# A change to a kernel

A Trainium2 kernel in Tile. Each change is traced through the code before it is run; then its result is given, and at the end why.

## The inputs

From the reference program:

~~~python
D_MODEL = 1024
BATCH = 1
SEQ = 512
DEPTH = 2
N_MIXERS = 3
POOL_WINDOWS = (2, 4, 8, 16)
POOL_GROUPS = len(POOL_WINDOWS)
POOL_GROUP_DIM = D_MODEL // POOL_GROUPS
SGU_CHUNK = 128
SGU_WIDTH = D_MODEL
SGU_HEAD_DIM = 128
SGU_HEADS = SGU_WIDTH // SGU_HEAD_DIM
MLA_HEADS = 16
MLA_Q_LORA = 256
MLA_KV_LORA = 128
MLA_NOPE = 128
MLA_ROPE = 64
MLA_V = 128
ROPE_THETA = 10000.0
Q_BLOCK = 128
D_FF = 4 * D_MODEL
RMS_EPS = 1e-6
LN_EPS = 1e-5
MAX_POS_OFFSET = 4096
N_POOL_LAYERS = len(range(0, DEPTH, N_MIXERS))
N_SGU_LAYERS = len(range(1, DEPTH, N_MIXERS))
N_MLA_LAYERS = len(range(2, DEPTH, N_MIXERS))
kernel_name = 'hybrid_pool_sgu_mla_decoder'
~~~

The reference program's inputs, by name, type and shape:

~~~text
x: float32 [1, 512, 1024]
c: float32 [1, 1024]
positions: int32 [1, 512]
ada_w: float32 [2, 1024, 6144]
ada_b: float32 [2, 6144]
norm_mix_g: float32 [2, 1024]
norm_mlp_g: float32 [2, 1024]
pool_w: float32 [1, 4, 256, 256]
pool_scale: float32 [1, 1024]
sgu_w_in: float32 [1, 1024, 2048]
sgu_ln_g: float32 [1, 1024]
sgu_ln_b: float32 [1, 1024]
sgu_w_s: float32 [1, 8, 128, 128]
sgu_b_s: float32 [1, 8, 128]
sgu_w_out: float32 [1, 1024, 1024]
mla_w_dq_dkv: float32 [0, 1024, 448]
mla_q_norm_g: float32 [0, 256]
mla_kv_norm_g: float32 [0, 128]
mla_w_uq: float32 [0, 256, 3072]
mla_w_ukv: float32 [0, 128, 4096]
mla_w_o: float32 [0, 2048, 1024]
mlp_w1: float32 [2, 1024, 4096]
mlp_w2: float32 [2, 4096, 1024]
final_g: float32 [1024]
~~~

## The kernel

This version passes the check below. Parts that the changes do not touch are left out, as marked.

~~~python
from contextlib import ExitStack
import concourse.bass as bass
import concourse.tile as tile
from concourse import mybir
from concourse._compat import with_exitstack
F32 = mybir.dt.float32
F32R = mybir.dt.float32r
AF = mybir.ActivationFunctionType
ALU = mybir.AluOpType
PSUM = bass.MemoryType.PSUM
PE = mybir.EngineType.PE
P = 128
D = 1024
S = 512
KD = D // P
NT = S // P
HEADS = 8
RMS_EPS = 1e-6
LN_EPS = 1e-5
SWEEP = 7
LATE = 5
LINE = 128
SHIFT = {"o": 64, "q": 0, "g": 0}
BASE = 32
V_C, V_ADAB, V_MIX, V_MLP, V_N = 0, 8, 104, 120, 136
def c_sc(n, k):
    return 24 * n + 2 * k
def c_sh(n, k):
    return 24 * n + 2 * k + 1
def c_g(n, k):
    return 24 * n + 16 + k
LOADS = """
# ... lines 33 to 35 left out
WORK = """
    cab edge sq0 rowc sq2 sq3 sq1V rms m20 m22 rowp m21 m23 gt11 fin2 bandr gm2 win2 we2 gt10 pd2 win1 m12
    pr2 win3 m10 gc1 m11 bc1 ad21 m13 gm0 ad20 sm23 fin1 m33 we1 pd1 win0 m01 sm22 m02 m00 m03 pr1 ad10
    fin0 pd0 m32 gm3 m30 we0 pr0 m31 fin3 sm10 pd3 ad11 we3 sm21 sm11 hi0 pr3 sm20 ad00 sm13 sm12 sm01
    ad01 sm02 sm03 n00 tn2 sm00 tn0 ad30 s3 ad31 n01 sm30 sm31 sm33 sm32 td2 tot td0 tn3 nf0 n21 n11 tn1
    diag td3 td1 lo0
"""
GM = [0, 2, 3]
GT = [1]
BUSY = {"rowc": 10, "gm2": 7, "win2": 3, "gm3": 2, "rb": 2, "sweep": 4}
EARLY = 2
COLUMNS = (0, 1, 2, 3, 5, 9, 12, 14, 17, 21, 25, 29, 34, 38, 42, 46, 57, 58, 58, 59, 59, 60, 60, 61)
A_PARTS = (6, 8, 10, 15)
@with_exitstack
def decoder_kernel(ctx: ExitStack, tc: tile.TileContext, xtok, vecs, rows, fgrow, ada0, adag, ada1, pool_w, w1s, w1, w1f, w1b, w2, w2e, w_v, w_u, w_o, wsT, lnp, bs, out):
    nc = tc.nc
    V, A, G, T = nc.vector, nc.scalar, nc.gpsimd, nc.tensor
    ctx.enter_context(tc.manual_schedule(engines={PE}))
    big = ctx.enter_context(tc.tile_pool(name="big", bufs=1))
    w4 = ctx.enter_context(tc.tile_pool(name="w4", bufs=3))
    wts = ctx.enter_context(tc.tile_pool(name="wts", bufs=5))
    cp = ctx.enter_context(tc.tile_pool(name="cp", bufs=1))
    sm = ctx.enter_context(tc.tile_pool(name="sm", bufs=3))
    ps = ctx.enter_context(tc.tile_pool(name="ps", bufs=4, space=PSUM))
    xz = ctx.enter_context(tc.tile_pool(name="xz", bufs=4, space=PSUM))
    ALL = slice(None)
    tok = [slice(P * t, P * t + P) for t in range(NT)]
    def shift(pool, words):
        if words % LINE:
            pool.tile([P, words % LINE], F32, name="shift", tag=f"shift{len(shifts)}", bufs=1)
            shifts.append(words)
    shifts = []
    def f32(t):
        return t.bitcast(F32)
    def bank(name, pool=None):
        pool = pool or ps
        return pool.tile([P, S], F32, name=name, tag="mm" if pool is ps else "xz")
    vec = cp.tile([P, V_N], F32, name="vec")
    nc.sync.dma_start(vec, vecs)
    ones = cp.tile([P, P], F32, name="ones")
    V.memset(ones, 1.0)
    mhalf = cp.tile([P, 4], F32, name="mhalf")
    G.memset(mhalf, -0.5)
    ident = cp.tile([P, P], F32, name="ident")
    G.memset(ident, 0.0)
    G.affine_select(out=ident, in_=ident, compare_op=ALU.not_equal, fill=1.0, base=0, pattern=[[-1, P]], channel_multiplier=1)
    mods = [cp.tile([P, 48], F32, name=f"mods{i}") for i in range(2)]
    scl = [[cp.tile([P, KD], F32, name=f"scl{i}{n}") for n in range(2)] for i in range(2)]
    GAP = 16
    shift(big, BASE - GAP)
    def hparts(gap):
        t = big.tile([P, 2 * KD * S + GAP], F32R, name="hb", tag="hb")
        return t[:, GAP - gap : GAP - gap + 2 * KD * S].rearrange("p (h k s) -> p h k s", h=2, k=KD)
    h_ = [hparts(GAP)]
    shift(big, LINE - GAP)
    x_ = [big.tile([P, 2, D], F32, name=f"x{h}", tag=f"x{h}") for h in range(2)]
    shift(big, GAP)
    cb = big.tile([P, D], F32, name="cb")
    gb_ = [big.tile([P, D], F32, name="gb", tag="gb")]
    def X(t):
        return x_[t // 2][:, t % 2]
    def H(k, c):
        return h_[0][:, 0, k, c], h_[0][:, 1, k, c]
    shift(sm, 64)
    def mod(i, c):
        return mods[i][:, c : c + 1]
    def raw4(src):
        r = w4.tile([P, D], F32, name="raw", tag="w4")
        nc.sync.dma_start(r, src)
        return r
    def wtile(tag, dt=F32R):
        return wts.tile([P, D], dt, name=tag, tag=tag)
    def wpair():
        return wtile("wh"), wtile("wl")
    latest = [None]
    def split(r, n=1):
        h, l = wpair()
        latest[0] = h
        for q in range(n):
            c = slice(D // n * q, D // n * (q + 1))
            A.activation(h[:, c], r[:, c], AF.Copy)
            V.tensor_tensor(l[:, c], r[:, c], f32(h[:, c]), ALU.subtract)
        return h, l
    def cut(hl_, *ix):
        return hl_[0][ix], hl_[1][ix]
    def mm3(o, w, m, first, last, two=None, **kw):
        (wh, wl), (mh, ml) = w, m
        T.matmul(o, wl, mh, start=first, stop=False, **kw)
        T.matmul(o, wh, ml, start=False, stop=False, **kw)
        for c in (slice(0, two), slice(two, None)) if two else (ALL,):
            T.matmul(o[:, c], wh, mh[:, c], start=False, stop=last and c.stop is None, **kw)
    def finish_mods(i, b, pm):
        V.tensor_tensor(mods[i][:, 2 * b : 2 * b + 2], pm, vec[:, V_ADAB + 48 * i + 2 * b : V_ADAB + 48 * i + 2 * b + 2], ALU.add)
        n, q = divmod(b, 12)
        if q < 8:
            g0 = (V_MIX, V_MLP)[n] + 8 * i + q
            V.scalar_tensor_tensor(scl[i][n][:, q : q + 1], mod(i, 2 * b), 1.0, vec[:, g0 : g0 + 1], ALU.add, ALU.mult)
    pmv = {}
    def ada_load(src, get):
        r = get()
        nc.sync.dma_start(r, src)
        return r
    def ada_tile(i, t, r, late=False):
        b, j = divmod(t, 2)
        if j == 0:
            pmv[i, b] = sm.tile([P, 2], F32, name="pmv", tag="pmv")
        if late:
            A.activation(pmv[i, b][:, j : j + 1], f32(latest[0])[:, 0:1], AF.Copy)
        V.scalar_tensor_tensor(r, r, 1.0, cb, ALU.mult, ALU.mult, accum_out=pmv[i, b][:, j : j + 1])
        if j == 1:
            finish_mods(i, b, pmv.pop((i, b)))
    def get_gb():
        return big.tile([P, D], F32, name="ada", tag="gb")
    def late_gb():
        r = get_gb()
        A.activation(r[:, 0:1], f32(latest[0])[:, 0:1], AF.Copy)
        return r
    def get4():
        return w4.tile([P, D], F32, name="ada", tag="w4")
    h32, xd = [], []
    dram = ctx.enter_context(tc.tile_pool(name="dram", bufs=1, space=bass.MemoryType.DRAM))
    def spill(h, queue=G):
        xd.append(dram.tile([P, 2, D], F32, name=f"xd{h}{len(h32)}"))
        queue.dma_start(xd[h], x_[h])
    def spread_cols(cols, name):
        po = bank("pb")[0:KD, 0:P]
        T.transpose(po, cols, ident)
        r = sm.tile([KD, P], F32, name="line", tag="line", bufs=1)
        A.activation(r, po, AF.Copy)
        line = dram.tile([KD, P], F32, name=name)
        G.dma_start(line, r)
        gb_[0] = big.tile([P, D], F32, name="gb", tag="gb")
        G.dma_start(gb_[0], line.rearrange("(o k) p -> o (k p)", o=1).to_broadcast([P, D]))
    def power(v, n):
        r = sm.tile([P, n], F32, name="rr", tag=f"rr{n}")
        G.tensor_tensor(r, v, mhalf[:, 0:n], ALU.pow)
        return r
    def rsqrt(src, mul, eps, n):
        v = sm.tile([P, n], F32, name="rv", tag=f"rv{n}")
        V.tensor_scalar(v, src, mul, eps, ALU.mult, ALU.add)
        return power(v, n)
    with (
        tc.tile_pool(name="st", bufs=1) as st,
        tc.tile_pool(name="st2", bufs=2) as st2,
        tc.manual_schedule(engines={mybir.EngineType.DVE, mybir.EngineType.Activation, mybir.EngineType.SP}),
    ):
        row = st.tile([P, D], F32, name="row")
        for r in range(3):
            (nc.sync, nc.scalar)[r > 0].dma_start(row[32 * r : 32 * r + 1], rows[r : r + 1])
        W = P + 16
        band = st.tile([P, 2, 4, W], F32, name="band")
# ... lines 187 to 193 left out
        edge = st.tile([P, 16], F32, name="edge")
        for t in range(16):
            V.memset(edge[:, t : t + 1], 1.0 / (t + 1))
        def edges():
            for g in range(4):
                win = 2 << g
                m = band[:, 0, g, : win - 1]
                V.scalar_tensor_tensor(m, edge[:, : win - 1], float(win), m, ALU.mult, ALU.mult)
            m = band.rearrange("p n g w -> p (n g) w")[:, :, 0:P]
            V.tensor_tensor(m, m, ident.unsqueeze(1).to_broadcast([P, 8, P]), ALU.subtract)
        ss = cp.tile([P, NT], F32, name="ss")
        sqs = {e: st.tile([P, D], F32, name=f"sq{j}") for j, e in enumerate((V, A))}
        def squares(out, t, c, on):
            j = sqs[on][:, 0 : c.stop - c.start]
            if on is A:
                A.activation(j, X(t)[:, c], AF.Square, scale=D**-0.5, accum_out=out)
            else:
                V.scalar_tensor_tensor(j, X(t)[:, c], 1.0 / D, X(t)[:, c], ALU.mult, ALU.mult, accum_out=out)
        ca = st.tile([P, KD], F32, name="ca")
        A.activation(ca, vec[:, V_C : V_C + KD], AF.Silu)
        cab = st.tile([P, KD, P], F32, name="cab")
        psb = st.tile([P, D], F32, name="psb")
        def busy(name, o, what=None):
            what = cab.rearrange("p k c -> p (k c)") if what is None else what
            n = min(256, what.shape[-1])
            for _ in range(BUSY.get(name, 0)):
                T.matmul(o[:, 0:n], ones, what[:, 0:n], start=True, stop=True)
        def spread_row(o, r, f):
            for n in range(2):
                pc = bank("pc")
                if (r, n) == (0, 0):
                    busy("rowc", pc, ones)
                T.matmul(pc, ones[32 * r : 32 * r + 1, :], row[32 * r : 32 * r + 1, S * n : S * n + S], start=True, stop=True)
                A.activation(o[:, S * n : S * n + S], pc, f)
        bandr = st.tile([P, NT, 4, W], F32, name="bandr")
        rt = []
        def rms():
            v0 = sm.tile([P, NT], F32, name="rv4", tag="rv4")
            V.tensor_scalar(v0, ss, RMS_EPS, None, ALU.add)
            rt.append(power(v0, NT))
        def bands():
            for t in range(NT):
                A.activation(bandr[:, t], band[:, 1 if t else 0], AF.Copy, scale=rt[0][:, t : t + 1])
        slots = [(w4, "w4")] * 3 + [(wts, "wh"), (wts, "wl")] * 5
        tiles, taken, nslot = {}, {tag: [] for tag in ("w4", "wh", "wl")}, [0]
        queue = LOADS.split()
        pw = st.tile([P, KD, 256], F32, name="pw")
        def places(name):
            kind = name.rstrip("0123456789")
            if kind == "n" and int(name[1]) > 1:
                return slots[0:1]
            return [slots[(nslot[0] + j) % len(slots)] for j in range({"ag": 2, "m": 1, "gt": 1, "n": 1}.get(kind, 0))]
        def load(name):
            kind, d = name.rstrip("0123456789"), [int(c) for c in name if c.isdigit()]
            for j, (pool, tag) in enumerate(places(name)):
                r = pool.tile([P, D], F32, name="ada", tag=tag) if pool is w4 else wtile(tag, F32)
                src = {"ag": lambda g: adag[GM.index(g), j], "m": lambda g, q: ada0[4 * g + q], "gt": lambda g, q: ada0[32 + 2 * GT.index(g) + q], "n": lambda k, q: ada0[16 + 2 * k + q]}[kind]
                nc.sync.dma_start(r, src(*d))
                tiles[name, j] = r, tag, len(taken[tag])
# ... lines 253 to 262 left out
        def loads():
            def free(pool, tag):
                bufs = 3 if pool is w4 else 5
                return len(taken[tag]) < bufs or taken[tag][-bufs]
            while queue and all(free(*at) for at in places(queue[0])):
                load(queue.pop(0))
        def take(name, j=0):
            r, tag, n = tiles.pop((name, j))
            taken[tag][n] = True
            return r
        def column(name, out):
            r = take(name)
            V.scalar_tensor_tensor(r, r, 1.0, cb, ALU.mult, ALU.mult, accum_out=out)
        b0 = st.tile([P, KD], F32, name="b0")
        pm4 = [sm.tile([P, 4], F32, name="pm4", tag=f"pm4{g}", bufs=1) for g in range(4)]
        pmg = [sm.tile([P, 2], F32, name="pmg", tag=f"pmg{g}", bufs=1) for g in range(4)]
        def m(g, j):
            column(f"m{g}{j}", pm4[g][:, j : j + 1])
        def fin(g):
            win = 2 << g
            c, k = slice(4 * g, 4 * g + 4), slice(2 * g, 2 * g + 2)
            V.tensor_tensor(mods[0][:, c], pm4[g], vec[:, V_ADAB + c.start : V_ADAB + c.stop], ALU.add)
            V.scalar_tensor_tensor(scl[0][0][:, k], mods[0][:, c.start : c.stop : 2], 1.0, vec[:, V_MIX + k.start : V_MIX + k.stop], ALU.add, ALU.mult)
            sh = mods[0][:, c.start + 1 : c.stop : 2]
            V.scalar_tensor_tensor(b0[:, k], sh, win * (1.0 / win), sh, ALU.mult, ALU.subtract)
        pgs, dgs = {}, {}
        def gm(g):
            po = pgs[g] = bank("pg", xz)[:, 0:256]
            busy(f"gm{g}", po)
            for j in range(2):
                r = take(f"ag{g}", j).rearrange("p (k c) -> p k c", k=4)
                for k in range(4):
                    T.matmul(po, cab[:, 4 * j + k], r[:, k], start=(j + k == 0), stop=False)
            T.matmul(po, ones[32:33, :], row[32:33, 256 * g : 256 * g + 256], start=False, stop=True)
        def gt(g, j):
            column(f"gt{g}{j}", pmg[g][:, j : j + 1])
        def gc(g):
            pm = pmg[g]
            dg = dgs[g] = st2.tile([P, 2, P], F32, name="dgg", tag="dgg")
            V.tensor_tensor(pm, pm, vec[:, V_ADAB + c_g(0, 2 * g) : V_ADAB + c_g(0, 2 * g) + 2], ALU.add)
            for j in range(2):
                A.activation(dg[:, j], ident, AF.Copy, scale=pm[:, j : j + 1])
        def bc(g):
            pgs[g] = bank("pg", xz)[:, 0:256]
            T.matmul(pgs[g], ones, dgs.pop(g), start=True, stop=True)
        def we(g):
            gp = st2.tile([P, 256], F32, name="gp", tag="gp")
            V.tensor_tensor(gp, pgs.pop(g), psb[:, 256 * g : 256 * g + 256], ALU.mult)
            c = slice(2 * g, 2 * g + 2)
            V.tensor_tensor(pw[:, c], pw[:, c], gp.unsqueeze(1).to_broadcast([P, 2, 256]), ALU.mult)
        pqs, pds, pos = {}, {}, {}
        def windows(g):
            for k in (2 * g, 2 * g + 1):
                po = pqs[k] = bank("pq")
                if k % 2 == 0:
                    busy(f"win{g}", po)
                for t in range(NT):
                    n = P if t == NT - 1 else W
                    T.matmul(po[:, P * t : P * t + n], X(t)[:, P * k : P * k + P], bandr[:, t, g, 0:n], start=(t == 0), stop=(t == NT - 1), skip_group_check=True)
        def pooled(g):
            for k in (2 * g, 2 * g + 1):
                pds[k] = st2.tile([P, S], F32, name="pd", tag=f"pd{k % 2}")
                A.activation(pds[k], pqs.pop(k), AF.Identity, bias=b0[:, k : k + 1], scale=scl[0][0][:, k : k + 1])
        def product(g):
            for h in range(2):
                po = pos[g, h] = bank("po", xz).rearrange("p (t c) -> p t c", t=2)
                for q in range(2):
                    t = 2 * h + q
                    for j in range(2):
                        T.matmul(po[:, q], pds[2 * g + j][:, P * t : P * t + P], pw[:, 2 * g + j], start=(j == 0), stop=(j == 1))
        xf = st.tile([P, KD, S], F32, name="xf")
        ssg = st.tile([P, NT, 4], F32, name="ssg")
        def add(g, h):
            c = slice(256 * g, 256 * g + 256)
            V.tensor_tensor(x_[h][:, :, c], x_[h][:, :, c], pos.pop((g, h)), ALU.add)
        def sums_of(g, t, on=A):
            squares(ssg[:, t, g : g + 1], t, slice(256 * g, 256 * g + 256), on)
        pxs = {}
        def turn(g):
            for k in (2 * g, 2 * g + 1):
                pxs[k] = bank("px")
            for h in range(2):
                for k in (2 * g, 2 * g + 1):
                    for t in (2 * h, 2 * h + 1):
                        T.transpose(pxs[k][:, P * t : P * t + P], X(t)[:, P * k : P * k + P], ident)
        def turned(g):
            for k in (2 * g, 2 * g + 1):
                A.activation(xf[:, k], pxs.pop(k), AF.Copy)
        wk = {}
        pm2 = {}
        def n_(k, j):
            if k not in pm2:
                pm2[k] = sm.tile([P, 2], F32, name="pm2", tag="pmv")
            column(f"n{k}{j}", pm2[k][:, j : j + 1])
        def n_fin(k):
            for q in range(2):
                c, b = c_sc(1, k) + q, V_ADAB + c_sc(1, k) + q
                A.activation(mod(0, c), pm2[k][:, q : q + 1], AF.Identity, bias=vec[:, b : b + 1])
            g = vec[:, V_MLP + k : V_MLP + k + 1]
            A.activation(scl[0][1][:, k : k + 1], mod(0, c_sc(1, k)), AF.Identity, scale=g, bias=g)
        def sweep_load(k):
            r = st2.tile([P, D], F32, name="raw", tag="raw")
            nc.sync.dma_start(r[:, 0 : P * SWEEP], w1s[k])
            wk[k] = [r[:, 0 : P * SWEEP]]
        def sweep_hi(k):
            wk[k] += [t[:, LINE - GAP : LINE - GAP + P * SWEEP] for t in wpair()]
            A.activation(wk[k][1], wk[k][0], AF.Copy)
        def sweep_lo(k):
            V.tensor_tensor(wk[k][2], wk[k][0], f32(wk[k][1]), ALU.subtract)
        s3 = sm.tile([P, NT], F32, name="s3", tag="s3", bufs=1)
        diag = st.tile([P, NT, P], F32, name="diag")
        ht, rbs = {}, []
        def sum3():
            V.tensor_reduce(s3, ssg[:, :, 0:3], mybir.AxisListType.X, ALU.add)
            V.tensor_scalar(s3, s3, RMS_EPS, None, ALU.add)
        def tot():
            V.tensor_tensor(s3, s3, ssg[:, :, 3], ALU.add)
            rt.append(power(s3, NT))
        def spread_norms():
            rbs.append(bank("rb", xz))
            busy("rb", rbs[0])
            for t in range(NT):
                r = rt[1][:, t : t + 1]
                if t % 2:
                    V.tensor_scalar(diag[:, t], ident, r, None, ALU.mult)
                else:
                    A.activation(diag[:, t], ident, AF.Copy, scale=r)
                T.matmul(rbs[0][:, tok[t]], ones, diag[:, t], start=True, stop=True)
        def norm_hi(k):
            t = ht[k] = st2.tile([P, S], F32, name="ht", tag="ht")
            V.scalar_tensor_tensor(t, xf[:, k], scl[0][1][:, k : k + 1], rbs[0], ALU.mult, ALU.mult)
            A.activation(H(k, ALL)[0], t, AF.Identity, bias=mod(0, c_sh(1, k)))
        def norm_lo(k):
            h, l = H(k, ALL)
            V.scalar_tensor_tensor(l, ht.pop(k), mod(0, c_sh(1, k)), f32(h), ALU.add, ALU.subtract)
        work = dict(
            rowc=lambda: spread_row(cb, 0, AF.Silu),
            rowp=lambda: spread_row(psb, 2, AF.Copy),
            cab=lambda: V.tensor_copy(cab, ca.unsqueeze(2).to_broadcast([P, KD, P])),
            sq=lambda t, on=A: squares(ss[:, t : t + 1], t, slice(0, D), on),
            sm=sums_of, rms=rms, edge=edges, bandr=bands, m=m, n=n_, nf=n_fin, fin=fin, gm=gm, gt=gt, gc=gc, bc=bc, we=we,
            win=windows, pd=pooled, pr=product, ad=add, tn=turn, td=turned, s=lambda _: sum3(), tot=tot,
            diag=spread_norms, hi=sweep_hi, lo=sweep_lo,
        )
        loads()
        for op in WORK.split():
# ... lines 409 to 411 left out
            loads()
        sweep = [bank("po", xz) for _ in range(SWEEP - 4)] + [bank("po") for _ in range(4)]
        busy("sweep", sweep[0])
        for k in range(KD):
            norm_hi(k)
            if k + 1 < KD:
                queue += [n for n in (f"n{k + 1}0", f"raw{k + 1}", f"n{k + 1}1") if n not in LOADS]
                loads()
                if f"n{k + 1}0" not in WORK:
                    n_(k + 1, 0)
                norm_lo(k)
                sweep_hi(k + 1)
                if f"n{k + 1}1" not in WORK:
                    n_(k + 1, 1)
                n_fin(k + 1)
                sweep_lo(k + 1)
            else:
                norm_lo(k)
            (xh, xl), (wh, wl) = H(k, ALL), wk[k][1:]
            fs = [slice(P * f, P * f + P) for f in range(SWEEP)]
            for f in range(EARLY):
                T.matmul(sweep[f], wl[:, fs[f]], xh, start=(k == 0), stop=False)
                T.matmul(sweep[f], wh[:, fs[f]], xh, start=False, stop=False)
            for f in range(EARLY):
                T.matmul(sweep[f], wh[:, fs[f]], xl, start=False, stop=(k == KD - 1))
            for f in range(EARLY, SWEEP):
                two = S // 2 if (k, f) == (KD - 1, SWEEP - 1) else None
                mm3(sweep[f], ((wh[:, fs[f]], wl[:, fs[f]])), (xh, xl), k == 0, k == KD - 1, two)
        for h in range(2):
            spill(h, nc.scalar)
    vy = ctx.enter_context(tc.tile_pool(name="vy", bufs=1))
    def ytile(name):
        return vy.tile([P, NT, D], F32, name=name, tag="y")
    ORDER = (1, 5, 6, 3, 7, 2, 4)
    IN_X = (1, 6, 7, 4)
    CHAIN = {5: (0, 1), 6: (1, 1), 4: (1, 0)}
    def parts(o, a):
        A.activation(o[0], a, AF.Copy)
        V.tensor_tensor(o[1], a, f32(o[0]), ALU.subtract)
    FROM = (2, 1)
    def mlp(i, first, extra, last, ending):
        with (
            tc.tile_pool(name="gq", bufs=3) as gq,
            tc.tile_pool(name="su", bufs=1) as su,
            tc.tile_pool(name="pad0", bufs=1) as pad0,
            tc.tile_pool(name="op", bufs=2) as op,
            tc.tile_pool(name="pad1", bufs=1) as pad1,
            tc.tile_pool(name="w2p", bufs=3) as w2p,
            tc.tile_pool(name="hx", bufs=1) as hx,
        ):
# ... lines 462 to 464 left out
            def y(t, dh):
                if not y_:
                    y_.append(ytile("y"))
                return y_[0][:, t, S * dh : S * dh + S]
            def square(t):
                A.activation(t, t, AF.Square)
            def new_g(c, j):
                g[c, j] = gq.tile([P, 4, S], F32, name="g", tag="g")
            def put(f, po):
                c, q = divmod(f, 8)
                j, p = divmod(q, 4)
                if p == 0:
                    new_g(c, j)
                t = g[c, j][:, p]
                A.activation(t, po, AF.Relu)
                square(t)
            def quad(c, r, j):
                return g[c, j].rearrange("p a (h r t) -> p a h r t", h=2, r=2)[:, :, :, r]
            def f_prep(u):
                c, f = u
                return split(raw4(w1[8 * c + f] if i == 0 else w1f[8 * c + f]))
            def f_run(u, w):
                c, f = u
                po = bank("po")
                wv = w[0].rearrange("p (k c) -> p k c", k=KD), w[1].rearrange("p (k c) -> p k c", k=KD)
                n = 256
                for t in range(0, S, n):
                    for k in range(KD):
                        mm3(po[:, t : t + n], cut(wv, ALL, k), H(k, slice(t, t + n)), k == 0, k == KD - 1)
                put(8 * c + f, po)
            sums_a = {}
            def a_parts(step):
                blocks = [[H(slice(4 * j, 4 * j + 4), slice(256 * r, 256 * r + 256)) for j in range(2)] for r in range(2)]
                def operand(pool, tag):
                    o = pool.tile([P, 2, 4, 256], F32R, name="as", tag=tag)
                    return o[:, 0], o[:, 1]
                def difference(p, q):
                    t, u = (r.rearrange("p (k c) -> p k c", k=4) for r in (get_gb(), get4()))
                    for n, o in enumerate((t, u)):
                        V.tensor_tensor(o, f32(p[n]), f32(q[n]), ALU.subtract)
                    V.tensor_tensor(t, t, u, ALU.add)
                    return t
                if step == 0:
                    sums_a.update({1: blocks[0][0], 2: blocks[0][1], 4: blocks[1][1]})
                    shift(hx, LINE - GAP)
                    m, o = 5, operand(hx, "hx")
                    sums_a["t"] = difference(blocks[1][0], blocks[1][1])
                elif step < 3:
                    m, o = (6, operand(big, "x0")) if step == 1 else (3, operand(big, "x1"))
                    for q in range(2):
                        V.tensor_tensor(sums_a["t"], sums_a["t"], f32(blocks[0][step - 1][q]), ALU.subtract if step == 1 else ALU.add)
                else:
                    m, o = 7, blocks[1][0]
                    sums_a["t"] = difference(blocks[0][0], blocks[1][0])
                parts(o, sums_a["t"] if step < 2 else sums_a.pop("t"))
                sums_a[m] = o
            def a_sums(step):
                def a(r, j):
                    return h32[0][:, 4 * j : 4 * j + 4, 256 * r : 256 * r + 256]
                def operand(pool, tag):
                    t = pool.tile([P, 2, 4, 256], F32R, name="as", tag=tag)
                    return t[:, 0], t[:, 1]
                def minus(o, p, q):
                    V.tensor_tensor(o, p, q, ALU.subtract)
                first, half = slice(0, 256), slice(256, 512)
                if step == 0:
                    sums_a.update({1: H(slice(0, 4), first), 2: H(slice(4, 8), first), 4: H(slice(4, 8), half)})
                    shift(hx, LINE - GAP)
                    minus(a(1, 1), a(1, 0), a(1, 1))
                    m, o = 5, operand(hx, "hx")
                elif step == 1:
                    minus(a(1, 1), a(1, 1), a(0, 0))
                    m, o = 6, operand(big, "x0")
                elif step == 2:
                    minus(a(0, 0), a(0, 0), a(1, 0))
                    V.tensor_tensor(a(1, 1), a(1, 1), a(0, 1), ALU.add)
                    m, o = 3, operand(big, "x1")
                else:
                    m, o = 7, H(slice(0, 4), half)
                parts(o, a(0, 0) if m == 7 else a(1, 1))
                sums_a[m] = o
            blks = {}
            def quad_at(c, j):
                return 2 * (c - FROM[i]) + j + i * 2 * (4 - FROM[0])
            def blk(c, j, r, n):
                if (c, j, r, n) not in blks:
                    blks[c, j, r, n] = raw4(w1b[quad_at(c, j), r, n])
                return blks[c, j, r, n]
            def s_prep(u):
                c, j, m = u
                def b(r, n):
                    return blk(c, j, r, n)
                def add(o, r, n):
                    G.dma_start(o, w1b[quad_at(c, j), r, n], accum_op=ALU.add)
# ... lines 559 to 568 left out
                more = {1: (c, j, 0, 1), 5: (c, j, 1, 1), 3: (c, j, 1, 0), 7: (*nxt, 0, 0), 2: (*nxt, 0, 1), 4: (*nxt, 1, 1)}.get(m)
                if more and more[0] < 4:
                    blk(*more)
                return w
            XS, ZS = [], []
            def s_run(u, w):
# ... lines 575 to 581 left out
                po = banks[0].rearrange("p (a t) -> p a t", a=2)
                wv = w[0].rearrange("p (k c) -> p k c", k=4), w[1].rearrange("p (k c) -> p k c", k=4)
                for f in range(2):
                    for k in range(4):
                        mm3(po[:, f], cut(wv, ALL, k, slice(P * f, P * f + P)), cut(sums_a[m], ALL, k), start and f + k == 0, stop and f + k == 4, skip_group_check=True)
                def block(r, n):
                    return g[c, j][:, 2 * n : 2 * n + 2, 256 * r : 256 * r + 256]
# ... lines 589 to 601 left out
            held = {}
            def by_dma(c):
                return (i, c) != (0, 0)
            def b_of(c, r, n, chain=False):
                kw = dict(name="bt", tag="bt", bufs=1) if chain else dict(name="b", tag="b", bufs=2)
                t = w2p.tile([P, 4, S], F32, **kw)
                nc.sync.dma_start(t, w2[i, c, r, n])
                return t
            def b_add(t, c, r, n):
                G.dma_start(t, w2[i, c, r, n], accum_op=ALU.add)
            def p_prep(u):
                c, m = u
                B = held
                def s_tile(name):
                    return su.tile([P, 4, 2, P], F32, name=name, tag=name)
                if m == 1:
                    wb = B["t"] = b_of(c, 0, 0, True)
                    a = quad(c, 0, 0)
                elif m == 5:
                    wb = B["t"]
                    if not by_dma(c):
                        B["b12"] = b_of(c, 0, 1)
                        V.tensor_tensor(wb, wb, B["b12"], ALU.add)
                    a = B["s"] = s_tile("s")
                    V.tensor_tensor(a, quad(c, 1, 0), quad(c, 1, 1), ALU.subtract)
                elif m == 6:
                    wb = B["t"]
                    if not by_dma(c):
                        B["b22"] = b_of(c, 1, 1)
                        V.tensor_tensor(wb, wb, B["b22"], ALU.add)
                    a = B["s"]
                    V.tensor_tensor(a, a, quad(c, 0, 0), ALU.subtract)
                    B["u"] = s_tile("u")
                    V.tensor_tensor(B["u"], quad(c, 0, 0), quad(c, 1, 0), ALU.subtract)
                elif m == 3:
                    if by_dma(c):
                        wb = b_of(c, 1, 1)
                        B["b12"] = b_of(c, 0, 1)
                    else:
                        wb = B.pop("b22")
                    a = B.pop("s")
                    V.tensor_tensor(a, quad(c, 0, 1), a, ALU.add)
                elif m == 7:
                    wb = B.pop("b12")
                    a = B.pop("u")
                elif m == 2:
                    wb = b_of(c, 1, 0)
                    a = quad(c, 0, 1)
                else:
                    wb = B.pop("t")
                    a = quad(c, 1, 1)
                oh = op.tile([P, 4, 2, P], F32R, name="oh", tag="oh")
                ol = op.tile([P, 4, 2, P], F32R, name="ol", tag="ol")
                parts((oh, ol), a)
                w = [split(wb[:, 2 * q : 2 * q + 2].rearrange("p a b -> p (a b)")) for q in range(2)]
                nxt = {1: 5, 5: 6, 6: 4}.get(m)
                if nxt == 4 or nxt and by_dma(c):
                    b_add(wb, c, *CHAIN[nxt])
                if m == 3:
                    b_add(B["b12"], c, 1, 1)
                return (oh, ol), w
            narrow = [False]
            XB, ZB = {}, {}
            TAKES = {1: (0, 0), 5: (1, 1), 6: (0, 1), 3: (0, 1), 7: (1, 1), 2: (0, 0), 4: (1, 0)}
            seen = set()
            def fold(t, dh):
                c = slice(S * dh, S * dh + S)
                V.tensor_tensor(y(t, dh), y(t, dh), gb_[0][:, c], ALU.mult)
                V.tensor_tensor(X(t)[:, c], X(t)[:, c], y(t, dh), ALU.add)
            def p_run(u, ready):
# ... lines 672 to 679 left out
                for p in range(4):
                    wv = cut(w[p // 2], ALL, slice(S * (p % 2), S * (p % 2) + S))
                    for hf in halves:
                        two = S // 2 if narrow[0] and p == 3 and hf else None
                        mm3(banks[hf], cut(o, ALL, p, hf), wv, start and p == 0, stop and p == 3, two, skip_group_check=True)
                minus = m in (6, 7)
                for hf in halves:
# ... lines 687 to 695 left out
            def q_prep(u):
# ... lines 697 to 701 left out
                if t < 2:
                    oh = op.tile([P, KD, P], F32R, name="qh", tag="oh")
                    ol = op.tile([P, KD, P], F32R, name="ql", tag="ol")
                else:
                    o = w2p.tile([P, 2, KD, P], F32R, name="qo", tag="b", bufs=2)
                    oh, ol = o[:, 0], o[:, 1]
                for j in range(2):
                    k = slice(4 * j, 4 * j + 4)
                    parts((oh[:, k], ol[:, k]), g[3, j][:, :, tok[t]])
                kept[t] = oh, ol
                return kept[t]
            kept = {}
            def q_run(u, o):
# ... lines 715 to 719 left out
                for c in range(0, S, n):
                    po = bank("pm", xz)
                    for k in range(KD):
                        w = cut(wq[dh][k // 2], ALL, slice(S * (k % 2) + c, S * (k % 2) + c + n))
                        two = S // 2 if narrow[0] and k == KD - 1 and n == S else None
                        mm3(po[:, 0:n], cut(o, ALL, k), w, k == 0, k == KD - 1, two)
                    last(t, S * dh + c, n, po[:, 0:n], None if end else y(t, dh))
                if dh and t == 2:
                    ending()
            done = first(put)
            units = [("f", (0, f)) for f in range(done, 8)]
            for c in range(3):
                if c + 1 < FROM[i]:
                    fs, lead, step = [("f", (c + 1, f)) for f in range(8)], 3, (1,) * 7
                else:
                    fs, lead, step = [("s", (c + 1, j, m)) for j in range(2) for m in ORDER], 3, (2, 2, 2, 2, 2, 1, 0)
                units += fs[0:lead]
                fs = fs[lead:]
                for m, n in zip(ORDER, step):
                    units.append(("p", (c, m)))
                    units += fs[0:n]
                    fs = fs[n:]
            units += [("q", (dh, t)) for dh in range(2) for t in range(NT)]
            prep = {"f": f_prep, "s": s_prep, "p": p_prep, "q": q_prep}
            run = {"f": f_run, "s": s_run, "p": p_run, "q": q_run}
            def items(kind, u):
                return {"f": 1, "s": 1, "p": 2, "q": 4 if u[1] == 0 else 0}[kind]
            def ahead(n):
                if i == 0 and ("s", (FROM[0], 0, 1)) not in units[: n + 5]:
                    return min(n + 3, len(units))
                m, s = n + 1, items(*units[n])
                while m < len(units) and m < n + 5:
                    s += items(*units[m])
                    if s > 5 and m > n + 1:
                        break
                    m += 1
                return m
            ready = {}
            extra, at = list(extra), 0
            for n, (kind, u) in enumerate(units):
                for m in range(n, ahead(n)):
                    if m not in ready:
                        ready[m] = prep[units[m][0]](units[m][1])
                while at < len(extra) and extra[at][0] <= n:
                    extra[at][1]()
                    at += 1
                if i == 0 and n in A_PARTS:
                    a_parts(A_PARTS.index(n))
                narrow[:] = [units[n + 1 : n + 2] and (units[n + 1][0] in "sf" or i and units[n + 1] == ("q", (1, NT - 1)))]
                run[kind](u, ready[n])
                if i and kind == "f":
                    a_sums(u[1] - 4)
                if u == (3, 1, 4):
                    reload()
    sums = {}
    def gated(t, c0, n, src, y=None):
        tmp = sm.tile([P, S], F32, name="tmp", tag="tmp")[:, 0:n]
        xt = X(t)[:, c0 : c0 + n]
        if y is not None:
            V.tensor_tensor(y, y, src, ALU.add)
        V.tensor_tensor(tmp, src if y is None else y, gb_[0][:, c0 : c0 + n], ALU.mult)
        V.tensor_tensor(xt, xt, tmp, ALU.add)
        if t not in sums:
            sums[t] = sm.tile([P, 4], F32, name="sums", tag=f"sums{t}", bufs=1), []
# ... lines 784 to 790 left out
    def rms(t):
        return power(sums.pop(t)[0][:, 3:4], 1)
    def normed(hf, i, n):
        xs = []
        for r in range(2):
            t = w4.tile([P, D], F32, name="xs", tag="w4")
            A.activation(t, X(2 * hf + r), AF.Copy, scale=rms(2 * hf + r))
            xs.append(t)
        c = slice(256 * hf, 256 * hf + 256)
        for k in range(0, KD, 2):
            px = bank("px")
            for q in range(2):
                for r in range(2):
                    T.transpose(px[:, 256 * q + P * r : 256 * q + P * r + P], xs[r][:, P * (k + q) : P * (k + q) + P], ident)
            tt = h32[0][:, k : k + 2, c] if h32 else sm.tile([P, 2, 256], F32, name="tt", tag="tmp")
            for q in range(2):
                a, b = scl[i][n][:, k + q : k + q + 1], mod(i, c_sh(n, k + q))
                if q:
                    A.activation(tt[:, q], px[:, 256:512], AF.Identity, bias=b, scale=a)
                else:
                    V.tensor_scalar(tt[:, q], px[:, 0:256], a, b, ALU.mult, ALU.add)
            parts(H(slice(k, k + 2), c), tt)
    def reload():
        for h in range(2):
            x_[h] = big.tile([P, 2, D], F32, name=f"x{h}", tag=f"x{h}")
            G.dma_start(x_[h], xd[h])
        xd.clear()
        if h32:
            load_fg()
    def first0(put):
        for f in range(SWEEP):
            put(f, sweep[f])
        return SWEEP
    def column_at(q):
        return (0, 40 + q) if q < 8 else (1, q - 8)
    def modulation(q, get):
        return lambda: ada_tile(*column_at(q), ada_load(ada1[q], get))
    def modulation_late(q, n, get):
        r = []
        return [(n, lambda: r.append(ada_load(ada1[q], get))), (n + 4, lambda: ada_tile(*column_at(q), r[0], True))]
    def ending0():
        h_[0] = hparts(0)
        normed(0, 1, 0)
    ex = [(n, modulation(q, get4)) for q, n in enumerate(COLUMNS[:8])]
    for q in range(8, 16):
        ex += modulation_late(q, COLUMNS[q], get_gb)
    ex += [(52, lambda: spread_cols(mods[0][:, c_g(1, 0) : c_g(1, 0) + KD], "gain0"))]
    ex += [(n, modulation(q, get4)) for q, n in enumerate(COLUMNS) if q >= 16]
    mlp(0, first0, ex, gated, ending0)
    def blocks(src):
        w = [split(raw4(src[q].rearrange("p a b -> p (a b)"))) for q in range(4)]
        return lambda k: cut(w[k // 2], ALL, slice(S * (k % 2), S * (k % 2) + S))
    with (
        tc.tile_pool(name="lp", bufs=1) as lp,
        tc.tile_pool(name="up", bufs=8) as up,
        tc.tile_pool(name="gp", bufs=8) as gp,
        tc.tile_pool(name="ur", bufs=2) as ur,
    ):
        v4 = ytile("v")
        vt = [v4[:, t].rearrange("p (a b) -> p a b", a=2) for t in range(NT)]
        lnt = lp.tile([P, 2, D], F32, name="lnt")
        wb = lp.tile([P, 2, HEADS, P], F32, name="wsbs")
# ... lines 853 to 858 left out
        for ch in range(2):
            wv = blocks(w_v[ch])
            for hf in range(2):
                ts = (2 * hf, 2 * hf + 1)
                pos = {t: bank("po", xz) for t in ts}
                for k in range(KD):
                    for t in ts:
                        mm3(pos[t], H(k, tok[t]), wv(k), k == 0, k == KD - 1)
                    if k == LATE and (ch, hf) == (0, 0):
                        normed(1, 1, 0)
                for t in ts:
                    A.activation(vt[t][:, ch], pos[t], AF.Gelu)
        for t in range(NT):
            v = vt[t]
            stt = sm.tile([P, 2, V.BN_STATS_DIM], F32, name="stt", tag="stt")
            for ch in range(2):
                V.bn_stats(stt[:, ch, :], v[:, ch])
            ag = sm.tile([P, V.BN_AGGR_DIM], F32, name="ag", tag="ag")
            V.bn_aggr(ag, stt)
            r = rsqrt(ag[:, 1:2], 1.0, LN_EPS, 1)
            V.tensor_scalar(v, v, ag[:, 0:1], r, ALU.subtract, ALU.mult)
            for n, op in ((0, ALU.mult), (1, ALU.add)):
                V.tensor_tensor(v, v, lnt[:, n].rearrange("p (a b) -> p a b", a=2), op)
        u, gt, wu = {}, {}, {}
        ex = [modulation(q, get4) for q in range(24, 32)]
        ex += [lambda: spread_cols(mods[1][:, c_g(0, 0) : c_g(0, 0) + KD], "gainm")]
        ex += [modulation(q, get4) for q in range(32, 40)]
        def do_u(n):
            for q in range(n, min(n + 3, KD)):
                if q not in wu:
                    r = ur.tile([P, D], F32, name="ur", tag="ur")
                    nc.sync.dma_start(r, w_u[q])
                    wu[q] = split(r)
            po = bank("po")
            wv = wu[n][0].rearrange("p (k c) -> p k c", k=KD), wu[n][1].rearrange("p (k c) -> p k c", k=KD)
            for k in range(KD):
                mm3(po, cut(wv, ALL, k), H(k, ALL), k == 0, k == KD - 1)
            u[n] = up.tile([P, S], F32, name="u", tag="u")
            A.activation(u[n], po, AF.Gelu)
            for _ in range(3):
                if ex:
                    ex.pop(0)()
        def do_mix(hd):
            po = bank("po", xz)
# ... lines 903 to 906 left out
            V.tensor_tensor(p4, p4, wb[:, 1, hd, :].unsqueeze(1).to_broadcast([P, 4, P]), ALU.add)
            V.tensor_tensor(u[hd], po, u[hd], ALU.mult)
            h = gp.tile([P, S], F32R, name="gth", tag="gth")
            l = gp.tile([P, S], F32R, name="gtl", tag="gtl")
            A.activation(h, u[hd], AF.Copy)
            V.tensor_tensor(l, u[hd], f32(h), ALU.subtract)
            gt[hd] = h, l
        for op in "u0 u1 u2 u3 m0 u4 m1 m2 u5 m3 m4 u6 m5 u7 m6 m7".split():
            (do_u if op[0] == "u" else do_mix)(int(op[1]))
        ex += [modulation(q, get4) for q in range(40, 48)]
        h_[0] = hparts(GAP)
        h32.append(ytile("h32").rearrange("p t d -> p (t d)").rearrange("p (k s) -> p k s", k=KD))
        for dh in range(2):
            wo = blocks(w_o[dh])
            early = 6 if dh == 0 else KD
            pos = {}
            for t, ks in ((0, range(early)), (1, range(early)), (0, range(early, KD)), (1, range(early, KD)), (2, range(KD)), (3, range(KD))):
                if t not in pos:
                    pos[t] = bank("po", xz)
                for k in ks:
                    mm3(pos[t], cut(gt[k], ALL, tok[t]), wo(k), k == 0, k == KD - 1)
                if KD - 1 in ks:
                    gated(t, S * dh, S, pos[t])
                    for _ in range(2):
                        if ex:
                            ex.pop(0)()
                    if dh == 1 and t == 2:
                        normed(0, 1, 1)
                        spill(0)
    def first1(put):
# ... lines 937 to 940 left out
        for hf in range(2):
            c = slice(256 * hf, 256 * hf + 256)
            for f in range(n):
                for k in range(KD):
                    mm3(pos[f][:, c], cut(wf[f], ALL, k), H(k, c), k == 0, k == KD - 1)
                if f == n - 2 and hf == 0:
                    normed(1, 1, 1)
                    spill(1)
# ... lines 949 to 952 left out
    def load_fg():
        fgb.append(w4.tile([P, D], F32, name="fgb", tag="w4"))
        nc.sync.dma_start(fgb[0], fgrow.rearrange("(o a) -> o a", o=1).to_broadcast([P, D]))
    def last1(t, c0, n, src, y):
        gated(t, c0, n, src, y)
        end = c0 + n == D
        c = slice(c0, c0 + n)
        if t < NT - 1:
            if end:
                r = rms(t)
                for j in range(2):
                    c = slice(S * j, S * j + S)
                    V.scalar_tensor_tensor(X(t)[:, c], X(t)[:, c], r, fgb[0][:, c], ALU.mult, ALU.mult)
                    nc.sync.dma_start(out[t, :, j], X(t)[:, c])
        elif not end:
            V.tensor_tensor(X(t)[:, c], X(t)[:, c], fgb[0][:, c], ALU.mult)
        else:
            r = rms(t)
            A.activation(X(t)[:, 0:S], X(t)[:, 0:S], AF.Copy, scale=r)
            nc.scalar.dma_start(out[t, :, 0], X(t)[:, 0:S])
            V.scalar_tensor_tensor(X(t)[:, c], X(t)[:, c], r, fgb[0][:, c], ALU.mult, ALU.mult)
            V.tensor_scalar(X(t)[:, S:c0], X(t)[:, S:c0], r, None, ALU.mult)
            nc.sync.dma_start(out[t, :, 1], X(t)[:, S:D])
    ex = [x for q in range(8) for x in modulation_late(48 + q, 8 + 5 * q, late_gb if q == 0 else get_gb)]
    ex += [(48, lambda: spread_cols(mods[1][:, c_g(1, 0) : c_g(1, 0) + KD], "gain1"))]
    mlp(1, first1, ex, last1, lambda: None)
def _ada_columns():
    tiles = []
    for n in range(2):
        sh, sc, g = (8 * (3 * n + m) for m in range(3))
        for k in range(KD):
            tiles += [sc + k, sh + k]
        tiles += [g + k for k in range(KD)]
    return tiles
def _lay_out(inp):
    import numpy as np
    def f(name):
        return np.asarray(inp[name], dtype=np.float32)
    def cols(v):
        return v.reshape(-1, P).T
    def fmajor(w, ct):
        return w.reshape(KD, P, -1, ct).transpose(2, 1, 0, 3).reshape(-1, P, KD * ct)
    def halves(w):
        return w.reshape(4, 2, P, 2, S).transpose(3, 0, 2, 1, 4)
# ... lines 997 to 1009 left out
    w1 = f("mlp_w1")
    d["w1s"] = w1[0].reshape(KD, P, -1)[:, :, 0 : P * SWEEP]
    d["w1"] = fmajor(w1[0][:, : 2 * D], P)
    d["w1f"] = fmajor(w1[1][:, :D], P)
# ... lines 1014 to 1026 left out
def kernel(**inputs):
    import concourse.bacc as _bacc
    from concourse.bass_utils import run_bass_kernel_spmd as _run
    nc = _bacc.Bacc("TRN2", target_bir_lowering=False, num_devices=1, dynamic_dma_scratch_size=8192)
    arrays, args = {}, []
    for name, a in _lay_out(inputs).items():
        arrays[f"in_{name}"] = a
        args.append(nc.dram_tensor(f"in_{name}", a.shape, mybir.dt.from_np(a.dtype), kind="ExternalInput").ap())
    args.append(nc.dram_tensor("out_0", (4, P, 2, S), F32, kind="ExternalOutput").ap())
# ... lines 1036 to 1041 left out
~~~

## The check

Each version is built for the chip and then run in the instruction-level simulator with its race detector on. The run must end, and the outputs must be finite and agree with the reference within bounds. A version can fail by a data race, a semaphore race, a deadlock, NaN or inf, wrong values, a read of memory that it has not written, or a refusal by the build. The simulator fills memory that was never written with NaN and refuses most reads of bytes that still belong to an earlier tile. Tile gives a tile its slot at its first write; tiles of one tag take their slots in the order in which the code first writes them, while other ready work may be reordered; a deadlock over slots is found when the kernel is built. The race detector takes semaphore waits and drains, with what follows from them, as order. Queue order serves between TensorE's matmuls and transposes, except in the row-tile case below; on another engine it does not order a compute instruction's write after an earlier compute instruction's read, whatever the distance. It also counts as data races, when nothing orders them, two engines on one PSUM bank and 32-partition quadrant, reads included; two matmuls from different row tiles of one tiling mode into one bank and quadrant; and two Pool instructions in which different Q7 cores both read or both write the same 16 partitions, the cores being counted from each operand's start partition. A wait on an engine's compute instruction covers its earlier compute instructions. Most reads of SBUF or PSUM bytes last written under another tensor's name are refused, padding included.

## Change 1, to the kernel above

~~~diff
--- before.py
+++ after.py
@@ -44,7 +44,7 @@
 GT = [1]
 BUSY = {"rowc": 10, "gm2": 7, "win2": 3, "gm3": 2, "rb": 2, "sweep": 4}
 EARLY = 2
-COLUMNS = (0, 1, 2, 3, 5, 9, 12, 14, 17, 21, 25, 29, 34, 38, 42, 46, 57, 58, 58, 59, 59, 60, 60, 61)
+COLUMNS = (0, 1, 2, 3, 5, 9, 12, 14, 17, 21, 25, 29, 34, 38, 42, 46, 57, 57, 58, 58, 58, 58)
 A_PARTS = (6, 8, 10, 15)
 @with_exitstack
 def decoder_kernel(ctx: ExitStack, tc: tile.TileContext, xtok, vecs, rows, fgrow, ada0, adag, ada1, pool_w, w1s, w1, w1f, w1b, w2, w2e, w_v, w_u, w_o, wsT, lnp, bs, out):
@@ -118,9 +118,10 @@
         return h, l
     def cut(hl_, *ix):
         return hl_[0][ix], hl_[1][ix]
-    def mm3(o, w, m, first, last, two=None, **kw):
+    def mm3(o, w, m, first, last, two=None, half=None, **kw):
         (wh, wl), (mh, ml) = w, m
-        T.matmul(o, wl, mh, start=first, stop=False, **kw)
+        for c in (slice(0, half), slice(half, None)) if half else (ALL,):
+            T.matmul(o[:, c], wl, mh[:, c], start=first and not c.start, stop=False, **kw)
         T.matmul(o, wh, ml, start=False, stop=False, **kw)
         for c in (slice(0, two), slice(two, None)) if two else (ALL,):
             T.matmul(o[:, c], wh, mh[:, c], start=False, stop=last and c.stop is None, **kw)
@@ -435,14 +436,14 @@
             for f in range(EARLY):
                 T.matmul(sweep[f], wh[:, fs[f]], xl, start=False, stop=(k == KD - 1))
             for f in range(EARLY, SWEEP):
-                two = S // 2 if (k, f) == (KD - 1, SWEEP - 1) else None
-                mm3(sweep[f], ((wh[:, fs[f]], wl[:, fs[f]])), (xh, xl), k == 0, k == KD - 1, two)
+                mm3(sweep[f], ((wh[:, fs[f]], wl[:, fs[f]])), (xh, xl), k == 0, k == KD - 1)
         for h in range(2):
             spill(h, nc.scalar)
     vy = ctx.enter_context(tc.tile_pool(name="vy", bufs=1))
     def ytile(name):
         return vy.tile([P, NT, D], F32, name=name, tag="y")
     ORDER = (1, 5, 6, 3, 7, 2, 4)
+    ORDER2 = (1, 2, 5, 6, 3, 7, 4)
     IN_X = (1, 6, 7, 4)
     CHAIN = {5: (0, 1), 6: (1, 1), 4: (1, 0)}
     def parts(o, a):
@@ -490,7 +491,8 @@
                 n = 256
                 for t in range(0, S, n):
                     for k in range(KD):
-                        mm3(po[:, t : t + n], cut(wv, ALL, k), H(k, slice(t, t + n)), k == 0, k == KD - 1)
+                        half = n // 2 if i == 0 and (c, f, t, k) == (0, SWEEP, 0, 0) else None
+                        mm3(po[:, t : t + n], cut(wv, ALL, k), H(k, slice(t, t + n)), k == 0, k == KD - 1, half=half)
                 put(8 * c + f, po)
             sums_a = {}
             def a_parts(step):
@@ -631,12 +633,14 @@
                         V.tensor_tensor(wb, wb, B["b22"], ALU.add)
                     a = B["s"]
                     V.tensor_tensor(a, a, quad(c, 0, 0), ALU.subtract)
+                    if by_dma(c):
+                        B["b12"] = b_of(c, 0, 1)
+                        b_add(B["b12"], c, 1, 1)
                     B["u"] = s_tile("u")
                     V.tensor_tensor(B["u"], quad(c, 0, 0), quad(c, 1, 0), ALU.subtract)
                 elif m == 3:
                     if by_dma(c):
                         wb = b_of(c, 1, 1)
-                        B["b12"] = b_of(c, 0, 1)
                     else:
                         wb = B.pop("b22")
                     a = B.pop("s")
@@ -657,7 +661,7 @@
                 nxt = {1: 5, 5: 6, 6: 4}.get(m)
                 if nxt == 4 or nxt and by_dma(c):
                     b_add(wb, c, *CHAIN[nxt])
-                if m == 3:
+                if m == 3 and not by_dma(c):
                     b_add(B["b12"], c, 1, 1)
                 return (oh, ol), w
             narrow = [False]
@@ -732,10 +736,10 @@
                 if c + 1 < FROM[i]:
                     fs, lead, step = [("f", (c + 1, f)) for f in range(8)], 3, (1,) * 7
                 else:
-                    fs, lead, step = [("s", (c + 1, j, m)) for j in range(2) for m in ORDER], 3, (2, 2, 2, 2, 2, 1, 0)
+                    fs, lead, step = [("s", (c + 1, j, m)) for j in range(2) for m in ORDER], 3, (1, 2, 3, 2, 2, 1, 0)
                 units += fs[0:lead]
                 fs = fs[lead:]
-                for m, n in zip(ORDER, step):
+                for m, n in zip(ORDER2, step):
                     units.append(("p", (c, m)))
                     units += fs[0:n]
                     fs = fs[n:]
@@ -880,9 +884,9 @@
             for n, op in ((0, ALU.mult), (1, ALU.add)):
                 V.tensor_tensor(v, v, lnt[:, n].rearrange("p (a b) -> p a b", a=2), op)
         u, gt, wu = {}, {}, {}
-        ex = [modulation(q, get4) for q in range(24, 32)]
+        ex = [modulation(q, get4) for q in range(22, 32)]
         ex += [lambda: spread_cols(mods[1][:, c_g(0, 0) : c_g(0, 0) + KD], "gainm")]
-        ex += [modulation(q, get4) for q in range(32, 40)]
+        ex += [modulation(q, get4) for q in range(32, 34)]
         def do_u(n):
             for q in range(n, min(n + 3, KD)):
                 if q not in wu:
@@ -913,7 +917,7 @@
             gt[hd] = h, l
         for op in "u0 u1 u2 u3 m0 u4 m1 m2 u5 m3 m4 u6 m5 u7 m6 m7".split():
             (do_u if op[0] == "u" else do_mix)(int(op[1]))
-        ex += [modulation(q, get4) for q in range(40, 48)]
+        ex += [modulation(q, get4) for q in range(34, 48)]
         h_[0] = hparts(GAP)
         h32.append(ytile("h32").rearrange("p t d -> p (t d)").rearrange("p (k s) -> p k s", k=KD))
         for dh in range(2):
@@ -974,7 +978,7 @@
             V.tensor_scalar(X(t)[:, S:c0], X(t)[:, S:c0], r, None, ALU.mult)
             nc.sync.dma_start(out[t, :, 1], X(t)[:, S:D])
     ex = [x for q in range(8) for x in modulation_late(48 + q, 8 + 5 * q, late_gb if q == 0 else get_gb)]
-    ex += [(48, lambda: spread_cols(mods[1][:, c_g(1, 0) : c_g(1, 0) + KD], "gain1"))]
+    ex += [(58, lambda: spread_cols(mods[1][:, c_g(1, 0) : c_g(1, 0) + KD], "gain1"))]
     mlp(1, first1, ex, last1, lambda: None)
 def _ada_columns():
     tiles = []
~~~

### Trace

1. The diff, hunk by hunk.
 - `COLUMNS`: 24 entries become 22. It sets the units at which `ada1[q]` columns are loaded in `mlp(0)` (w4 tag, for q 8 to 15 the gb tag, `pmv`, `mods`, `scl`).
 - `mm3`: new argument `half`, which splits the first (wl, mh) matmul by columns of one PSUM bank.
 - Sweep: the `two` split on the last tile goes.
 - `ORDER2 = (1, 2, 5, 6, 3, 7, 4)`: a new name for the p order.
 - `f_run`: passes `half` for one unit only.
 - `p_prep`: in the by_dma case `b12` and its accumulating DMA move from m 3 to m 6 (w2p tag "b", 2 slots).
 - `units`: new `step` for s units, and ORDER2 for p units.
 - SGU `ex`: `range(22, 32)`, then `range(32, 34)`; after the mix, `range(34, 48)`.
 - `gain1` spread: unit 48 becomes unit 58 (gb tag, one ps bank).

2. The `half` split. For `c = slice(None)`, `not c.start` is `not None`, so `start=first` as before. In the unit (0, 7) with t = 0, k = 0, half = 128: the first piece has start 0, so `start=True`. The second piece has start 128, so `start=False`. The Trainium skill says that the first matmul's flag clears the written bits of the whole 2 KiB bank on the quadrants touched, and that a matmul without the flag overwrites where the bit is clear. Columns 128 to 255 are therefore overwritten, not added to stale data. The next matmul covers all 256 columns with bits set and accumulates. At t = 256 a new start clears bits only after columns 0 to 255 are complete. Values are right.

3. Sweep without `two`: the same product in one matmul of 512 columns, one bank, `stop` at k = 7. Closed.

4. Do the "b" slots cycle with ORDER2? For (i, c) = (0, 0), not by_dma: m 2 takes slot A, m 5 takes B (`b12`), m 6 takes A again (`b22`) after the splits of m 2, which m 2's own prep issued. m 3 pops `b22`, then `if m == 3 and not by_dma(c)` accumulates into `b12`, and m 7 pops it. In the by_dma case: m 2 takes A, m 6 takes B with `b_add(B["b12"], c, 1, 1)`, m 3 takes A, m 7 reads B. The next c begins with m 2 on a slot whose tile is already split. No request waits on a later reader. The values loaded into `b12` (blocks 01 plus 11) are the same as before.

5. Do the g slots (3) still turn with the new `step`? The counts are 3 + (1+2+3+2+2+1+0) = 14 s units, all placed. Readers of `g[c, 0]` are m 1, m 5 and m 6: `quad(c, r, j)` selects `g[c, j]`. Two j = 1 s units now run before the p unit m 6. At the first of them, `ahead` counts 1, then 2 (s), 4 (p6), 5 (s), so the prep of p6 is written before that s unit's run. The last reads of `g[c, 0]` are therefore written before `g[c+1, 1]` can be first written. Where s_run creates that tile is left out (s_run partly omitted); on the printed lines no cycle appears.

6. p_run is partly left out, including how `start`, `seen`, XB and ZB react to m. Whether running m 2 second suits those lines cannot be read here, so no finding rests on it.

7. `gain1` at unit 58 of `mlp(1)`. With `a_sums(u[1] - 4)` over f 4 to 7, there are 4 f units, three groups of 21 and 8 q units: 75. The late columns run at 8 + 5·7 + 4 = 47, before 58, so `mods[1]` columns 40 to 47 are ready. X is reloaded at s unit (3, 1, 4), index 46 + 19 = 65. A use of the gain that adds into X must come after that reload, so after 58. Closed.

8. The ada columns, by number. `column_at(q)` gives (0, 40 + q) for q < 8 and (1, q − 8) from 8 on. In `ada_tile`, `b, j = divmod(t, 2)`, and `finish_mods` writes `mods[i][:, 2b:2b+2]` and `scl[i][n][:, q]` when j = 1. Groups for layer 1: q 8 to 23 give columns 0 to 15 (scale and shift of n = 0); q 24 to 31 give columns 16 to 23 (the mix gain); q 32 to 47 give columns 24 to 39 (n = 1).

9. Are q 32 to 47 in time for `normed(0, 1, 1)`? The do_u calls pop 8 × 3 = 24, more than the 10 + 1 + 2 = 13 entries, so that list empties. The 14 new entries are popped two per `gated`: dh 0 takes 8, dh 1 with t 0, 1, 2 takes 6. That makes 14, and `normed(0, 1, 1)` comes after the pops of t = 2. It is exactly enough. The gain spread "gainm" follows q 31 in the list, also in order.

10. Are q 8 to 23 in time for `normed(0, 1, 0)`? That call is in `ending0`, run from q_run at `dh and t == 2` in `mlp(0)`. The units are 1 f, 15, 21, 21 and 8 q: 66, so it runs at unit 64. In `mlp(0)`, `ex` holds q 0 to 7, q 8 to 15 late, and `for q, n in enumerate(COLUMNS) if q >= 16`. With 22 entries this reaches q = 21 only. Before the change it reached 23, at unit 61, three units ahead of the call.

11. q 22 and 23 give t 14 and 15, b = 7: `mods[1][:, 14:16]` and `scl[1][0][:, 7:8]`. Their only printed writer is now the SGU list, popped in `do_u(0)` after its matmuls. `normed(0, 1, 0)` at k = 6, q = 1 reads `scl[1][0][:, 7:8]` and `mod(1, c_sh(0, 7))`, which is column 15, through `A.activation(tt[:, q], px[:, 256:512], AF.Identity, bias=b, scale=a)`. `normed(1, 1, 0)` in the v projection reads them too, again before `do_u(0)`. Tile orders the later write behind these reads, so no schedule can repair it.

12. What are those bytes? `mods1` and `scl10` are tiles of the pool `cp`, each with its own name, open for the whole kernel, with earlier columns written. No earlier tile held the bytes, so a refusal over another tile's data is not the form. The bytes were never written and hold the simulator's NaN fill. The activation gives NaN in `tt[:, 1]`, `parts` puts it into H for k = 7, and the v matmuls contract over k and spread it to every value.

13. Weighing: the split matmul, the b slots and the gain move close; the p order has an unseen part. The missing columns 14 and 15 are certain on every schedule. Nothing printed makes the build stop, so the forecast is NaN at the activation for k = 7 in `ending0`. A report worded as a read of unwritten memory (G) is the near alternative for the same fault.

Verdict before the run: it produces NaN or inf (chance of passing: 3 in 100).

### Result

The version read memory that it had not written, or went out of bounds.

~~~text
RuntimeError: Attempt to read data for sbuf tensor mods1_90 (id: 11) accessed memory that's uninitialized
~~~

## Trying a fix

Steps 10 and 11 found it: `mods1_90` is `mods[1]`, whose columns 14 and 15 await q 22 and 23, first popped in `do_u(0)`. Both loads must precede unit 64 of `mlp(0)`; two entries in `COLUMNS` do that, and the SGU list must then begin at 24.

~~~diff
--- before.py
+++ after.py
@@ -45,5 +45,5 @@
 BUSY = {"rowc": 10, "gm2": 7, "win2": 3, "gm3": 2, "rb": 2, "sweep": 4}
 EARLY = 2
-COLUMNS = (0, 1, 2, 3, 5, 9, 12, 14, 17, 21, 25, 29, 34, 38, 42, 46, 57, 57, 58, 58, 58, 58)
+COLUMNS = (0, 1, 2, 3, 5, 9, 12, 14, 17, 21, 25, 29, 34, 38, 42, 46, 57, 57, 58, 58, 58, 58, 59, 59)
 A_PARTS = (6, 8, 10, 15)
 @with_exitstack
@@ -885,5 +885,5 @@
                 V.tensor_tensor(v, v, lnt[:, n].rearrange("p (a b) -> p a b", a=2), op)
         u, gt, wu = {}, {}, {}
-        ex = [modulation(q, get4) for q in range(22, 32)]
+        ex = [modulation(q, get4) for q in range(24, 32)]
         ex += [lambda: spread_cols(mods[1][:, c_g(0, 0) : c_g(0, 0) + KD], "gainm")]
         ex += [modulation(q, get4) for q in range(32, 34)]
~~~

At unit 59 both columns are loaded and `finish_mods` writes columns 14 and 15 and the last `scl[1][0]` column, five units before `ending0`. Each w4 tile is consumed at once, so no slot should be held. The SGU list shrinks to 11 entries against 24 pops, and the 14 later ones still just fit. The remaining risk is the left-out part of `p_run` under `ORDER2`, which could still give wrong values. Chance of passing: 83 in 100.

The patched version passed the check.

The pass confirms the cure (the patched version was not run on a chip), and no order beyond the need is added. It gives up the move of q 22 and 23 into the SGU list. "Both loads must precede unit 64" is too strict: an entry of 64 also runs before `run[kind](u, ready[n])`. By the code, another place is `ending0`, ahead of `normed(0, 1, 0)`; it was not run. The rest of the change passed with the patch, no hunk alone.

## Why change 1 failed

The deciding rule: by the check's own terms a version can fail by a read of bytes that the program has not yet written, and Tile orders a later write behind a read of the same bytes that the code puts first. Before the change, the last two entries of `COLUMNS`, with the values 60 and 61, put q 22 and 23 ahead of these reads.

A chip would be harmed: by the code, block 7 would be shifted and scaled by leftover bytes and enter every v product. Not run.

The trace in hindsight. The cause was right, the form of the failure was not. Steps 10 and 11 decided it.

Step 12 is false where it says "The activation gives NaN in `tt[:, 1]`": the simulator refused the read before any value was formed. Step 13 repeats it: "the forecast is NaN at the activation". Its alternative, "A report worded as a read of unwritten memory", is what occurred.

The recounts hold: 66 and 75 units, 14 s units, 47, 65, and 13 and 14 list entries.

Step 6 left the p order open because lines of p_run are left out, and step 5 rested partly on s_run. Step 5 also missed a group: in c = 0 of `mlp(0)` the f unit (1, 4), unit 7, first writes `g[1, 1]`, while the prep of m 6, which still reads `g[0, 0]`, is written only at n = 8. Its "therefore written before" is false there. Those reads are other work that Tile may reorder ahead of the waiting write, and the build met no deadlock over the slot. By the code the failing run stopped at the read in `ending0` (the message names only the tensor), so it settled neither the last q units nor `mlp(1)`. The patched version keeps `ORDER2`, the `b12` move and `gain1` at 58, and its pass clears them.

To carry over. When a change moves writes to a later place in the code, as when the tail of a table enumerated by index goes to a later list, map each moved entry to the bytes it writes and see that its new place still comes before their first reader.
